# A change to a kernel

A Trainium2 kernel in Tile for eight cores. Each change is traced through the code before it is run; then its result is given, and at the end why.

## The inputs

From the reference program:

~~~python
D_MODEL = 1024
BATCH = 1
SEQ = 1024
DEPTH = 1
SSD_HEADS = 16
SSD_HEAD_DIM = 64
SSD_INNER = SSD_HEADS * SSD_HEAD_DIM
SSD_GROUPS = 2
SSD_STATE = 128
SSD_BC = SSD_GROUPS * SSD_STATE
SSD_CONV = 4
SSD_CONV_DIM = SSD_INNER + 2 * SSD_BC
SSD_CHUNK = 128
DT_MIN = 0.001
DT_MAX = 0.1
ATT_HEADS = 16
ATT_KV_HEADS = 4
ATT_HEAD_DIM = 64
ATT_INNER = ATT_HEADS * ATT_HEAD_DIM
IDX_HEADS = 8
IDX_DIM = 64
TOPK_MAX = 256
Q_BLOCK = 128
MIX_WIDTH = SSD_INNER + ATT_INNER
IN_SPLITS = (SSD_INNER, SSD_CONV_DIM, SSD_HEADS,
             ATT_INNER, ATT_KV_HEADS * ATT_HEAD_DIM, ATT_KV_HEADS * ATT_HEAD_DIM,
             IDX_HEADS * IDX_DIM, IDX_DIM, IDX_HEADS)
D_IN_PROJ = sum(IN_SPLITS)
D_FF = 2816
FFN_CONV = 3
LN_EPS = 1e-5
RMS_EPS = 1e-5
DEEPNORM_ALPHA = (2 * DEPTH) ** 0.25
DEEPNORM_BETA = (8 * DEPTH) ** -0.25
kernel_name = "hymba_ssd_dsa_convffn_deepnorm"
_first_inputs = setup_float32
_narrow_inputs = setup_float32
~~~

The reference program's inputs, by name, type and shape, before any split over the cores:

~~~text
x: bfloat16 [1, 1024, 1024]
w_in: bfloat16 [1, 1024, 4696]
ssd_conv_w: bfloat16 [1, 4, 1536]
ssd_conv_b: bfloat16 [1, 1536]
dt_bias: bfloat16 [1, 16]
a_log: bfloat16 [1, 16]
d_skip: bfloat16 [1, 16]
ssd_norm_g: bfloat16 [1, 1024]
idx_k_norm_g: bfloat16 [1, 64]
idx_k_norm_b: bfloat16 [1, 64]
w_out: bfloat16 [1, 2048, 1024]
ln1_g: bfloat16 [1, 1024]
ln1_b: bfloat16 [1, 1024]
ffn_w_up: bfloat16 [1, 1024, 5632]
ffn_conv_w: bfloat16 [1, 3, 5632]
ffn_conv_b: bfloat16 [1, 5632]
ffn_w_down: bfloat16 [1, 2816, 1024]
ln2_g: bfloat16 [1, 1024]
ln2_b: bfloat16 [1, 1024]
~~~

## The kernel

This version passes the check below. Parts that the changes do not touch are left out, as marked.

~~~python
import concourse.bass as bass
from concourse import mybir
from concourse.libnrt import PhysicalAddress, get_dma_mask_from_physical, logical_to_physical_core_id
from concourse.masks import make_identity
BF = mybir.dt.bfloat16
F32 = mybir.dt.float32
I8 = mybir.dt.int8
I16 = mybir.dt.int16
I32 = mybir.dt.int32
ALU = mybir.AluOpType
ACTF = mybir.ActivationFunctionType
AX = mybir.AxisListType
RG = [list(range(8))]
ALPHA = 2.0 ** 0.25
ALPHA_HI = 1.1875
NEG = -1.0e30
INVIS = -1.875
INVIS_KEY = -0x3FF0
SC_SCALE = 2.0 ** -60
TOPK = 256
DMA_DEPTH = 3
def input_shard_spec():
    return {"x": (None, ("core_a", "core_b", "hbm"), None)}
def kernel(tc, ins, outs):
    nc = tc.nc
    V, S, G, PE, SP = nc.vector, nc.scalar, nc.gpsimd, nc.tensor, nc.sync
# ... lines 27 to 34 left out
    with es:
# ... lines 36 to 40 left out
        psB = es.enter_context(tc.psum_pool(name="psB", bufs=2))
        def ps1(shape, dt=F32, tag="ps1"):
            return psA.tile(shape, dt, name=tag, tag=tag)
        def ps2(shape, dt=F32):
            return psB.tile(shape, dt, name="ps2", tag="ps2")
        def wslot(name="wslot"):
            return wpool.tile([128, 8192], BF, name=name, tag="wslot", bufs=8)
        def f4(name):
            return work.tile([128, 1024], F32, name=name, tag="f4", bufs=3)
        def b2(name, dt=BF):
            return work.tile([128, 1024], dt, name=name, tag="b2", bufs=5)
        class Carve:
            def __init__(self, t):
                self.t, self.o = t, 0
            def take(self, n):
                v = self.t[:, self.o:self.o + n]
                self.o += n
                assert self.o <= 8192
                return v
        ident = const.tile([128, 128], BF, name="ident")
# ... lines 61 to 63 left out
        def sync_after(i, trig):
            tc.add_manual_dep(
                i.ins, trig.ins.name,
                mybir.DependencyInfo(mybir.DependencyClass.Sync, mybir.DependencyReason.DATA),
                reason="bandwidth",
            )
        def order(i, prev):
            tc.add_manual_dep(
                i.ins, prev.ins.name,
                mybir.DependencyInfo(mybir.DependencyClass.NoSync, mybir.DependencyReason.DATA),
                reason="order",
            )
        wq_hist = []
        def wload(dst, src):
            i = SP.dma_start(out=dst, in_=src)
            if wq_hist:
                order(i, wq_hist[-1])
            if len(wq_hist) >= DMA_DEPTH:
                sync_after(i, wq_hist[-DMA_DEPTH])
            wq_hist.append(i)
            return i
        def kview(c0, n):
            return w_in[:, c0:c0 + n].rearrange("(k p) c -> p k c", p=128)
        wA = wslot("wA")[:].rearrange("p (k c) -> p k c", c=1024)
# ... lines 88 to 92 left out
        xr = const.tile([128, 1024], BF, name="xr")
# ... lines 94 to 98 left out
        pid = SP.partition_id()
        pr1 = const.tile([60, 128], BF, name="pr1")
        pr4 = const.tile([24, 128], BF, name="pr4")
        pr2 = const.tile([88, 128], BF, name="pr2")
        pr3 = const.tile([88, 128], BF, name="pr3")
        hb = const.tile([128, 4, 64], BF, name="hb")
        S.dma_start(out=hb[:, 1, :], in_=ins["idx_k_norm_g"][0].partition_broadcast(128))
        S.dma_start(out=hb[:, 2, :], in_=ins["idx_k_norm_b"][0].partition_broadcast(128))
        nhalf = const.tile([128, 1], F32, name="nhalf")
        V.memset(nhalf[:], -0.5)
        warm = work.tile([128, 1], F32, name="warm")
        def preload(func, prevs):
            i = S.activation(warm[:], nhalf[:], func)
            for p in prevs:
                order(i, p)
            return i
        i_pre = preload(ACTF.Exp, [])
        order(S.dma_start(out=pr1[0:48, :], in_=ins["ssd_conv_w"][0].rearrange("j (t p) -> (j t) p", p=128)), i_pre)
        S.dma_start(out=pr1[48:60, :], in_=ins["ssd_conv_b"][0].rearrange("(t p) -> t p", p=128))
        S.dma_start(out=hb[:, 0, 0:16], in_=ins["dt_bias"][0].partition_broadcast(128))
        S.dma_start(out=hb[:, 0, 16:32], in_=ins["a_log"][0].partition_broadcast(128))
        S.dma_start(out=hb[:, 0, 32:48], in_=ins["d_skip"][0].partition_broadcast(128))
        ones1 = const.tile([1, 128], F32, name="ones1")
        V.memset(ones1[:], 1.0)
        onesm = const.tile([128, 128], BF, name="onesm")
        V.memset(onesm[:], 1.0)
        onesf = const.tile([128, 128], F32, name="onesf")
        V.memset(onesf[:], 1.0)
        pidi = const.tile([1, 1], I32, name="pidi")
        vpid = V.partition_id()
        V.store(pidi[:], vpid)
        pidf1 = const.tile([1, 1], F32, name="pidf1")
# ... lines 131 to 133 left out
        pidf = const.tile([128, 1], F32, name="pidf")
        V.tensor_copy(pidf[:], p_pid[:])
        first = const.tile([128, 1], F32, name="first")
        V.tensor_scalar(out=first[:], in0=pidf[:], scalar1=0.5, scalar2=None, op0=ALU.is_ge)
        t128 = const.tile([128, 1], F32, name="t128")
        V.tensor_scalar(out=t128[:], in0=pidf[:], scalar1=128.0, scalar2=None, op0=ALU.mult)
        def rstd(dst, var_ap, scale, eps):
            tmp = work.tile([128, dst.shape[1]], F32, name="rstmp", tag="rstmp%d" % dst.shape[1])
            V.tensor_scalar(out=tmp[:], in0=var_ap, scalar1=scale, scalar2=eps, op0=ALU.mult, op1=ALU.add)
            G.tensor_tensor(out=dst, in0=tmp[:], in1=nhalf[:].to_broadcast([128, dst.shape[1]]), op=ALU.pow)
        def tcols(src, n, name, chained=False):
            p = ps1([128, n], BF)
            i_t = PE.transpose(p[:], src[0:n, :], ident[0:n, 0:n])
            if chained:
                chain(i_t)
            t = const.tile([128, n], F32, name=name)
            S.copy(t[:], p[:])
            return t
        xT = work.tile([128, 1040], BF, name="xT", tag="xt")[:, 0:1024]
        def keep_warm0(n, prev=None):
            p = ps1([128, 512], tag="px")
            for _ in range(n):
                i = PE.matmul(p[:], ident[:], ident[:].unsqueeze(1).to_broadcast([128, 4, 128]), start=True, stop=True)
                if prev is not None:
                    order(i, prev)
            return i
# ... lines 160 to 164 left out
        def xk(k):
            return xT[:, k * 128:(k + 1) * 128]
# ... lines 167 to 170 left out
        LT = LTf.rearrange("p (c l) -> p c l", l=128)
# ... lines 172 to 185 left out
        def allgather(dst, src):
            with tc.collective(replica_groups=RG, shared_outs=[dst], sems=1) as cc:
                (recv,) = cc.sems
                inc = cc.remote_dma_broadcast_einops(dst, src, remote_sem=recv, repeat="R p f -> S p R f")
                cc.wait_inc(recv, inc, acquire=[dst])
                return cc.last_trigger
        def alltoall(dst, src):
            with tc.collective(replica_groups=RG, shared_outs=[dst], sems=1) as cc:
                (recv,) = cc.sems
                inc = cc.remote_dma_broadcast_einops(dst, src, remote_sem=recv, rearrange="R p S f -> S p R f")
                trig = cc.last_trigger
                cc.wait_inc(recv, inc, acquire=[dst])
                return trig
        def exchange(pairs):
            with tc.collective(replica_groups=RG, shared_outs=[d for d, _ in pairs], sems=len(pairs)) as cc:
                incs = [cc.remote_dma_broadcast_einops(d, a, remote_sem=sm, rearrange="R p S f -> S p R f") for (d, a), sm in zip(pairs, cc.sems)]
                for (d, _), n, sm in zip(pairs, incs, cc.sems):
                    cc.wait_inc(sm, n, acquire=[d])
        p_ki = ps1([128, 72])
        for k in range(8):
            i_kim = PE.matmul(p_ki[:], xk(k), wKW[:, k, :], start=(k == 0), stop=(k == 7))
        wi = const.tile([128, 8], F32, name="wi")
        V.tensor_copy(wi[:], p_ki[:, 64:72])
        st = work.tile([128, 6], F32, name="st")
        mv = work.tile([128, 2], F32, name="mv")
        V.bn_stats(st[:], p_ki[:, 0:64])
        V.bn_aggr(mv[:], st[:])
        dsend = const.tile([128, 8, 4], BF, name="dsend")
        drecv = const.tile([128, 8, 4], BF, name="drecv")
# ... lines 215 to 218 left out
        rki = work.tile([128, 1], F32, name="rki")
        rstd(rki[:], mv[:, 1:2], 1.0, 1e-5)
        V.tensor_copy(dsend[:, :, 0:2], p_dt[:])
        V.tensor_tensor(out=dsend[:, :, 2:4], in0=p_dt[:], in1=dsend[:, :, 0:2], op=ALU.subtract)
        kin = work.tile([128, 64], F32, name="kin")
        V.tensor_scalar(out=kin[:], in0=p_ki[:, 0:64], scalar1=mv[:, 0:1], scalar2=rki[:], op0=ALU.subtract, op1=ALU.mult)
        V.tensor_tensor(out=kin[:], in0=kin[:], in1=hb[:, 1, :], op=ALU.mult)
        ki2 = work.tile([128, 2, 64], BF, name="ki2")
        V.tensor_tensor(out=ki2[:], in0=kin[:].unsqueeze(1).to_broadcast([128, 2, 64]),
                        in1=hb[:, 2, :].unsqueeze(1).to_broadcast([128, 2, 64]), op=ALU.add)
        p_kt = ps1([128, 128], BF)
        i_kt = PE.transpose(p_kt[:], ki2[:].rearrange("p a b -> p (a b)"), ident[:])
        ki_send = const.tile([128, 128], BF, name="ki_send")
        i_ki = V.tensor_copy(ki_send[:], p_kt[:])
        kiT = const.tile([128, 8, 128], BF, name="kiT", tag="t2a")
        early = work.tile([128, 4096], BF, name="early", tag="c8")
# ... lines 235 to 239 left out
        pcx = const.tile([128, 5], F32, name="pcx")
        G.tensor_copy(pcx[:].unsqueeze(2), pc1[:].rearrange("p (j t) -> p j t", t=12)[:, :, bass.ds(gp, 1)])
        with tc.collective(replica_groups=RG, shared_outs=[xTall, kiT[:], drecv[:]], sems=3) as cc:
            sem_x, sem_k, sem_d = cc.sems
            inc_k = cc.remote_dma_broadcast_einops(kiT[:], ki_send[:], remote_sem=sem_k, repeat="R p f -> S p R f")
            inc_d = cc.remote_dma_broadcast_einops(drecv[:], dsend[:], remote_sem=sem_d, rearrange="R p S f -> S p R f")
            inc_x = cc.remote_dma_broadcast_einops(xTall, xT, remote_sem=sem_x, repeat="R p f -> S p R f")
            trig_x = cc.last_trigger
            cc.wait_inc(sem_k, inc_k, acquire=[kiT[:]])
            cc.wait_inc(sem_d, inc_d, acquire=[drecv[:]])
            for i in list(range(4, 20)) + list(range(4)):
                j, t = i % 4, i // 4
                wcol = pc1[:, j * 12 + 7 + t:j * 12 + 8 + t] if t else pcx[:, j:j + 1]
                i_pool = G.tensor_scalar(out=dcv[:, i, :], in0=ident[:], scalar1=wcol, scalar2=1.0, op0=ALU.mult, op1=ALU.mult)
                order(i_pool, trig_x)
            wait_x = cc.wait_inc(sem_x, inc_x, acquire=[xTall])
            order(wait_x, i_pool)
        order(G.tensor_scalar(out=xTh[:, :, 0:3], in0=xTall[:, bass.ds(gprev, 1), :].rearrange("p o (k f) -> p (o k) f", f=128)[:, :, 125:128],
                              scalar1=first[:], scalar2=1.0, op0=ALU.mult, op1=ALU.mult), wait_x)
        dtx = work.tile([128, 8, 2], F32, name="dtx")
# ... lines 260 to 262 left out
        dta = work.tile([128, 16], F32, name="dta")
        dtm = work.tile([128, 16], F32, name="dtm")
        alog = work.tile([128, 2], F32, name="alog")
# ... lines 266 to 268 left out
        i_pool = G.tensor_scalar(out=dtm[:], in0=dtx, scalar1=0.0, scalar2=1.0, op0=ALU.max, op1=ALU.mult)
        def wslice(c0):
            t = wsm.take(1024).rearrange("p (k c) -> p k c", c=128)
            return t, wload(t, w_in[:, bass.ds(c0, 128)].rearrange("(k p) c -> p k c", p=128))
        V.memset(qiz, 0.0)
        p_qi = ps1([128, 4, 128], tag="px")
        for ct in range(4):
            for k in range(8):
                i_m = PE.matmul(p_qi[:, ct, :], wA[:, k, 512 + ct * 128:640 + ct * 128], xk(k), start=(k == 0), stop=(k == 7))
                if ct == 0 and k == 0:
                    order(i_m, i_kt)
        i_qz = S.copy(qiz[0:64, :, 0, :], p_qi[0:64])
        V.tensor_copy(qiz[64:128, :, 1, :], p_qi[64:128])
        sync_after(wload(wBC[:, 4:8, :], kview(2048, 512)[:, 4:8, :]), i_qz)
        wXS, _ = wslice(1024 + pid * 128)
        wload(wA[:, :, 0:512], kview(3600, 512))
        wQ, _ = wslice(2576 + pid * 128)
        wZ, _ = wslice(pid * 128)
        fcw = ins["ffn_conv_w"][0].rearrange("j (t p) -> (j t) p", p=128)
        SP.dma_start(out=pr4[0:8, :], in_=ins["ln1_g"][0].rearrange("(t p) -> t p", p=128))
# ... lines 289 to 294 left out
        for h in range(8):
            order(V.tensor_scalar(out=dg[:, h * 128:(h + 1) * 128], in0=ident[:], scalar1=wi[:, h:h + 1], scalar2=SC_SCALE, op0=ALU.mult, op1=ALU.mult), i_ki)
        order(V.tensor_scalar(out=cmask, in0=iot[:], scalar1=t128[:], scalar2=INVIS, op0=ALU.is_gt, op1=ALU.mult), i_ki)
        tri = const.tile([128, 128], F32, name="tri")
        i_tri = V.tensor_scalar(out=tri[:], in0=iot[:, 0:128], scalar1=0.0, scalar2=None, op0=ALU.is_ge)
        order(i_tri, i_ki)
        mneg = const.tile([128, 128], BF, name="mneg")
        order(V.tensor_scalar(out=mneg[:], in0=iot[:, 0:128], scalar1=0.0, scalar2=NEG, op0=ALU.is_lt, op1=ALU.mult), i_ki)
        sel = const.tile([48, 16], BF, name="sel")
        order(V.tensor_tensor(out=sel[:], in0=ident[0:48, 0:16], in1=ident[0:48, 16:32], op=ALU.add), i_ki)
        V.tensor_tensor(out=sel[:], in0=sel[:], in1=ident[0:48, 32:48], op=ALU.add)
        aI = const.tile([128, 2, 128], BF, name="aI")
        for e, v in enumerate((ALPHA_HI, ALPHA - ALPHA_HI)):
            order(V.tensor_scalar(out=aI[:, e, :], in0=ident[:], scalar1=v, scalar2=None, op0=ALU.mult), i_ki)
        dD = const.tile([128, 2, 64], BF, name="dD")
        i_dD = V.tensor_tensor(out=dD[:], in0=ident[:].rearrange("p (a d) -> p a d", a=2),
                        in1=hb[:, 0, bass.ds(vpid * 2 + 32, 2)].unsqueeze(2).to_broadcast([128, 2, 64]), op=ALU.mult)
        dd_op = i_dD
# ... lines 313 to 316 left out
        vsend = Cpf[:, 1024:1536].rearrange("p (s f) -> p s f", f=64)
        p_sc = ps2([128, 1024])
        kiTf = kiT[:].rearrange("p r f -> p (r f)")
        pe_last = i_m
        rl = {}
        def chain(i):
            nonlocal pe_last
            order(i, pe_last)
            pe_last = i
        i_ra = i_rv = None
        class Chained:
            def matmul(self, *a, **k):
                i = PE.matmul(*a, **k)
                chain(i)
                return i
            def transpose(self, *a, **k):
                i = PE.transpose(*a, **k)
                chain(i)
                return i
        PC = Chained()
        def idx_qk(h, hf):
            nonlocal i_ra, i_rv
            p_s = ps1([128, 512], tag="ps1" if h % 2 else "px")
            chain(PE.matmul(p_s[:], qiz[:, h // 2, h % 2, :], kiTf[:, hf * 512:(hf + 1) * 512], start=True, stop=True))
            rl[h, hf] = two.tile([128, 1024], BF, name="relu", tag="pT" if hf else "pr")
            if hf == 0:
                i_ra = S.activation(rl[h, hf][:, 0:512], p_s[:], ACTF.Relu)
            else:
                i_rv = V.tensor_scalar(out=rl[h, hf][:, 0:512], in0=p_s[:], scalar1=0.0, scalar2=None, op0=ALU.max)
        for h in range(2):
            for hf in range(2):
                idx_qk(h, hf)
        for h in range(8):
            for hf in range(2):
                chain(PE.matmul(p_sc[:, hf * 512:(hf + 1) * 512], dg[:, h * 128:(h + 1) * 128], rl[h, hf][:, 0:512],
                                start=(h == 0), stop=(h == 7), skip_group_check=True))
                if h < 6:
# ... lines 354 to 356 left out
        V.tensor_tensor(out=scb[:], in0=p_sc[:], in1=cmask, op=ALU.add)
# ... lines 358 to 360 left out
        V.tensor_scalar(out=u[:], in0=raw, scalar1=-1.0, scalar2=-32768.0, op0=ALU.mult, op1=ALU.add)
        order(dd_op, V.tensor_tensor(out=key[:], in0=raw, in1=u[:], op=ALU.max))
        ta = work.tile([128, 1], F32, name="ta")
        cnts = work.tile([128, 15], F32, name="cnts")
        cnt = work.tile([128, 1], F32, name="cnt")
        inc = work.tile([128, 1], F32, name="inc")
        junk = b2("junk")
        V.memset(ta[:], 0.0)
        with tc.high_priority():
            for b in range(14, -1, -1):
                V.tensor_scalar(out=junk[:], in0=key[:], scalar1=ta[:], scalar2=None, op0=ALU.is_ge, op1=ALU.add, accum_out=cnts[:, b:b + 1])
                V.tensor_scalar(out=inc[:], in0=cnts[:, b:b + 1], scalar1=TOPK - 0.5, scalar2=float(2 ** b), op0=ALU.is_ge, op1=ALU.mult)
                V.scalar_tensor_tensor(out=ta[:], in0=inc[:], scalar=-float(2 ** (b - 1)) if b > 0 else -1.0, in1=ta[:], op0=ALU.add, op1=ALU.add)
            need = work.tile([128, 1], F32, name="need")
            nv = work.tile([128, 1], F32, name="nv")
# ... lines 376 to 378 left out
            for hf in range(2):
                sl = slice(hf * 512, (hf + 1) * 512)
                G.tensor_scalar(out=vd[:, sl], in0=key[:, sl], scalar1=ta[:], scalar2=1.0, op0=ALU.subtract, op1=ALU.mult)
            V.tensor_scalar(out=eq[:], in0=key[:], scalar1=ta[:], scalar2=None, op0=ALU.is_equal)
# ... lines 383 to 387 left out
            mb = const.tile([128, 1024], I8, name="mb")
            for hf in range(2):
                sl = slice(hf * 512, (hf + 1) * 512)
                i_cu = V.tensor_tensor_scan(out=cum[:, sl], data0=eq[:, sl], data1=eq[:, sl], initial=cum[:, 511:512] if hf else 0.0, op0=ALU.add, op1=ALU.bypass)
                if hf:
                    order(i_cu, i_mb0)
# ... lines 394 to 396 left out
        xbcT = work.tile([128, 3, 1024], BF, name="xbcT", tag="t6")
        for bi in range(2):
            p_bc = ps1([128, 2, 131], tag="px" if bi else "ps1")
            for g in range(2):
                for k in range(8):
                    PC.matmul(p_bc[:, g, :], wBC[:, k, bi * 256 + g * 128:bi * 256 + (g + 1) * 128], xTh[:, k, :], start=(k == 0), stop=(k == 7))
            S.copy(bco[:, bi * 2:bi * 2 + 2, :], p_bc[:])
        order(S.activation(dta[:], dta[:], ACTF.Exp), i_ra)
        ea_log = work.tile([128, 2], F32, name="ea_log")
        i_m = S.activation(ea_log[:], alog[:], ACTF.Exp)
        order(i_m, i_ra)
        i_ln = S.activation(dta[:], dta[:], ACTF.Ln, bias=1.0)
        order(i_ln, i_m)
        dt = work.tile([128, 16], F32, name="dt")
        G.tensor_tensor(out=dt[:], in0=dtm[:], in1=dta[:], op=ALU.add)
        dtA = work.tile([128, 16], F32, name="dtA")
        G.tensor_tensor(out=dtA[:].rearrange("p (c a) -> p c a", a=2), in0=dt[:].rearrange("p (c a) -> p c a", a=2),
                        in1=ea_log[:].unsqueeze(1).to_broadcast([128, 8, 2]), op=ALU.mult)
        lnd = work.tile([128, 16], F32, name="lnd")
        G.tensor_scalar(out=lnd[:], in0=dt[:], scalar1=1e-30, scalar2=1.0, op0=ALU.max, op1=ALU.mult)
        i_ln = S.activation(lnd[:], lnd[:], ACTF.Ln)
        i_pre = preload(ACTF.Silu, [i_ln])
        def project(w, hf):
            p = ps1([128, 512])
            for k in range(8):
                PC.matmul(p[:], w[:, k, :], xTall[:, hf * 4:(hf + 1) * 4, k * 128:(k + 1) * 128], start=(k == 0), stop=(k == 7))
            return p
        def proj_xs(hf):
            p = project(wXS, hf)
            S.copy(pre[:, 3 + hf * 512:3 + (hf + 1) * 512], p[:])
        p_a = ps2([128, 2, 16])
        PC.matmul(p_a[:, 0, :], tri[:], dtA[:], start=True, stop=True)
        PC.matmul(p_a[:, 1, :], onesf[:], dtA[:], start=True, stop=True)
        acs = work.tile([128, 16], F32, name="acs")
        nacs = work.tile([128, 16], F32, name="nacs")
        V.tensor_copy(nacs[:], p_a[:, 0, :])
        dte = work.tile([128, 16], F32, name="dte")
        V.tensor_tensor(out=dte[:], in0=nacs[:], in1=p_a[:, 1, :], op=ALU.subtract)
        G.tensor_scalar(out=acs[:], in0=nacs[:], scalar1=-1.0, scalar2=1.0, op0=ALU.mult, op1=ALU.mult)
        acs3 = work.tile([128, 48], BF, name="acs3")
        rem = work.tile([128, 16], F32, name="rem")
# ... lines 438 to 441 left out
        nacs2 = work.tile([128, 16], F32, name="nacs2")
        G.tensor_tensor(out=nacs2[:], in0=nacs[:], in1=lnd[:], op=ALU.add)
        proj_xs(0)
        for bi, dst in enumerate((bsend, csend)):
            p_cv = ps1([128, 2, 128], tag="px" if bi else "ps1")
            for g in range(2):
                t = bi * 2 + g
                for j in range(4):
                    PC.matmul(p_cv[:, g, :], dcv[:, 4 + t * 4 + j, :], bco[:, t, j:j + 128], start=(j == 0), stop=(j == 3))
            for g in range(2):
                t = bi * 2 + g
                i_bcs = S.activation(dst[:, g], p_cv[:, g, :].unsqueeze(1).to_broadcast([128, 4, 128]), ACTF.Silu, bias=pc1[:, 56 + t:57 + t])
                order(i_bcs, i_pre)
        acsT = work.tile([48, 128], BF, name="acsT")
        p_at = ps1([48, 128], BF, tag="px")
        PC.transpose(p_at[:], acs3[:], ident[:])
        V.tensor_copy(acsT[:], p_at[:])
        proj_xs(1)
        p_c0 = ps2([128, 1024])
        for hf in range(2):
            for j in range(4):
                PC.matmul(p_c0[:, hf * 512:(hf + 1) * 512], dcv[:, j, :], pre[:, j + hf * 512:j + hf * 512 + 512], start=(j == 0), stop=(j == 3))
        i_sx = S.activation(xbcT[:, 0, :], p_c0[:], ACTF.Silu, bias=pcx[:, 4:5])
        order(i_sx, i_bcs)
        order(S.activation(dte[:], dte[:], ACTF.Exp), i_sx)
        dtw = work.tile([128, 16], F32, name="dtw")
        G.tensor_tensor(out=dtw[:], in0=dte[:], in1=dt[:], op=ALU.mult)
        dec = work.tile([128, 16], F32, name="dec")
        order(S.activation(dec[:], p_a[:, 1, :], ACTF.Exp, scale=-1.0), i_sx)
        G.memset(dec[:, 0:2], 0.0)
        dec8 = work.tile([128, 1024], F32, name="dec8", tag="r1")
        G.tensor_copy(dec8[:].rearrange("p (a d c) -> p a d c", a=2, c=8),
                      dec[:].rearrange("p (c a) -> p a c", a=2).unsqueeze(2).to_broadcast([128, 2, 64, 8]))
        qT = const.tile([128, 1024], BF, name="qT")
        def proj_q(hf):
            p = project(wQ, hf)
            return S.activation(qT[:, hf * 512:(hf + 1) * 512], p[:], ACTF.Copy, scale=-(2.0 ** -64))
        exps = []
        def exps_c(a):
            for c4 in range(2):
                p_e = ps1([128, 4, 128], tag="px")
                for cc in range(4):
                    ca = (c4 * 4 + cc) * 2 + a
                    PC.matmul(p_e[:, cc, :], sel[:, ca:ca + 1].to_broadcast([48, 128]), acsT[:], start=True, stop=True)
                exps.append(S.activation(Ex[:, a, c4 * 512:(c4 + 1) * 512], p_e[:].rearrange("p a b -> p (a b)"), ACTF.Exp))
        def exps_l(q4):
            p_l = ps1([128, 4, 128], tag="px")
            PC.matmul(p_l[:], ident[:], mneg[:].unsqueeze(1).to_broadcast([128, 4, 128]), start=True, stop=False, skip_group_check=True)
            for hh in range(4):
                PC.matmul(p_l[:, hh, :], sel[:, q4 * 4 + hh:q4 * 4 + hh + 1].to_broadcast([48, 128]), acsT[:], start=False, stop=True, skip_group_check=True)
            for hh in range(4):
                h = q4 * 4 + hh
                exps.append(S.activation(LT[:, h, :], p_l[:, hh, :], ACTF.Exp, bias=nacs2[:, h:h + 1]))
        def rows(dst, t):
            p_t = ps1([128, 8, 128], BF, tag="px")
            for c in range(8):
                PC.transpose(p_t[:, c, :], xbcT[:, t, c * 128:(c + 1) * 128], ident[:])
            S.copy(dst, p_t[:].rearrange("p a b -> p (a b)"))
        def cb_rows(c4):
            p_cb = ps1([128, 4, 128], tag="px")
            for cc in range(4):
                sl = slice((c4 * 4 + cc) * 128, (c4 * 4 + cc + 1) * 128)
                PC.matmul(p_cb[:, cc, :], xbcT[:, 1, sl], xbcT[:, 2, sl], start=True, stop=True)
            S.copy(cbT[:, c4 * 4:(c4 + 1) * 4, :], p_cb[:])
        LT4 = LT.rearrange("p (c a) l -> p c a l", a=2)
        exps_c(0)
        zs = const.tile([128, 1024], BF, name="zs", tag="t2b")
        p_z = ps2([128, 1024])
        def proj_z(hf):
            for k in range(8):
                PC.matmul(p_z[:, hf * 512:(hf + 1) * 512], wZ[:, k, :], xTall[:, hf * 4:(hf + 1) * 4, k * 128:(k + 1) * 128], start=(k == 0), stop=(k == 7))
# ... lines 513 to 518 left out
        tz = f4("tz")
        S.activation(tz[:], p_z[:], ACTF.Tanh, scale=0.5)
        p_k = ps1([128, 2, 128])
        for t in range(2):
            for k in range(8):
                PC.matmul(p_k[:, t, :], wA[:, k, t * 128:(t + 1) * 128], xk(k), start=(k == 0), stop=(k == 7))
        for t in range(2):
            for hh in range(2):
                S.copy(ksend[:, t * 4 + hh * 2:t * 4 + hh * 2 + 2, :], p_k[hh * 64:(hh + 1) * 64, t, :].unsqueeze(1).to_broadcast([64, 2, 128]))
        p_v = ps1([128, 4, 64], tag="px")
        for k in range(8):
            PC.matmul(p_v[:].rearrange("p a b -> p (a b)"), xk(k), wA[:, k, 256:512], start=(k == 0), stop=(k == 7))
        S.copy(vsend.rearrange("p (n s) f -> p n s f", s=2), p_v[:].unsqueeze(2).to_broadcast([128, 4, 2, 64]))
        kT = const.tile([128, 2, 1024], BF, name="kT")
        order(G.memset(kT[64:128, 0, :], 0.0), i_pool)
        order(G.memset(kT[0:64, 1, :], 0.0), i_pool)
        Vt = const.tile([128, 8, 66], BF, name="Vt")
# ... lines 536 to 547 left out
        mall = work.tile([128, 8, 1024], I8, name="mall", tag="c8")
        with tc.collective(replica_groups=RG, shared_outs=[mall[:]], sems=2) as cc:
            halves = [(mall[:, :, hf * 512:(hf + 1) * 512], mb[:, hf * 512:(hf + 1) * 512], cc.sems[hf]) for hf in range(2)]
            incs = [cc.remote_dma_broadcast_einops(d, a, remote_sem=sm, repeat="R p f -> S p R f") for d, a, sm in halves]
            trig_m = cc.last_trigger
            for (d, _, sm), n in zip(halves, incs):
                cc.wait_inc(sm, n, acquire=[d])
        wO = []
        for c in range(2):
# ... lines 557 to 559 left out
            wO.append(t)
        wU, wD = [], []
        def load_up(c):
            nt = 4 if c < 5 else 2
            t = wslot()[:].rearrange("p (k f) -> p k f", f=1024)
            tv = t[:, :, 0:2 * nt * 128].rearrange("p k (b f) -> p k b f", b=2)
            src = w_up.rearrange("(k p) (b f) -> k p b f", p=128, b=2)
            for k in range(8):
                wload(tv[:, k], src[k, :, :, c * 512:c * 512 + nt * 128])
            wU.append(tv)
        def load_dn(c):
            n = 8 if c < 2 else 6
            t = wslot()[:].rearrange("p (k f) -> p k f", f=1024)
            for k in range(0, n, 2):
                wload(t[:, k:k + 2, :], w_dn[(c * 8 + k) * 128:(c * 8 + k + 2) * 128, :].rearrange("(k p) c -> p k c", p=128))
            wD.append(t)
        load_up(0)
        sync_after(wq_hist[-4], trig_m)
# ... lines 578 to 580 left out
        rsum = work.tile([128, 16], F32, name="rsum")
        nmax = work.tile([128, 16], F32, name="nmax")
        yaT = work.tile([128, 8, 128], BF, name="yaT", tag="ys")
# ... lines 584 to 586 left out
        yall = two.tile([128, 8, 2, 64], BF, name="yall", tag="pr")
        a_m, a_s, a_t, a_y, a_p, a_ps = {}, {}, {}, {}, {}, {}
        def att_scores(i):
            p_s = a_ps[i] = ps2([128, 1024])
            for j, a, o in items[i]:
                n = 128 * (j + 1)
                for h0 in range(0, n, 512):
                    h1 = min(n, h0 + 512)
                    PC.matmul(p_s[:, o + h0:o + h1], qT[:, j * 128:(j + 1) * 128], kT[:, a, h0:h1], start=True, stop=True)
        def att_exp(i):
# ... lines 597 to 599 left out
            for j, a, o in items[i]:
                n = 128 * (j + 1)
                c = slice(j * 2 + a, j * 2 + a + 1)
                sl = slice(o, o + n)
                a_m[i] = V.tensor_tensor_reduce(out=sm[:, sl], in0=p_s[:, sl], in1=mall[:, j, 0:n], scale=2.0 ** 61, scalar=3.0e38,
                                                op0=ALU.add, op1=ALU.min, accum_out=nmax[:, c])
                if i == 1:
                    order(a_m[i], a_m["lt"])
                a_m["exp"] = S.activation(pr[:, o * 2:o * 2 + n], sm[:, sl], ACTF.Exp, bias=nmax[:, c], scale=-1.0)
            a_s[i] = pr
        def att_transpose(i):
            pr = a_s.pop(i)
            p_pt = ps1([128, 8, 128], BF, tag="px")
            m = 0
            for j, a, o in items[i]:
                for t in range(j + 1):
                    PC.transpose(p_pt[:, m, :], pr[:, o * 2 + t * 128:o * 2 + (t + 1) * 128], ident[:])
                    m += 1
            pT = two.tile([128, 8, 128], BF, name="pT", tag="pT")
            if i % 2 == 0:
                V.tensor_copy(pT[:, 0:m, :], p_pt[:, 0:m, :])
            else:
                S.copy(pT[:, 0:m, :], p_pt[:, 0:m, :])
            a_t[i] = pT
        def att_values(i):
            pT = a_t.pop(i)
            m = 0
            for j, a, o in items[i]:
                if a == 0:
                    a_p[0] = ps1([128, 2, 66], tag="ps1" if j else "px")
                p_y = a_p[0]
                for t in range(j + 1):
# ... lines 632 to 636 left out
        def att_out(j0, j1, copy):
            p_yt = ps1([128, 8, 128], BF)
            for j in range(j0, j1):
                PC.transpose(p_yt[:, j, :], yall[:, j].rearrange("p a d -> p (a d)"), ident[:])
            return copy(yaT[:, j0:j1, :], p_yt[:, j0:j1, :])
        n_it = len(items)
# ... lines 643 to 655 left out
        for hf in range(2):
            sl = slice(hf * 512, (hf + 1) * 512)
            for a in range(2):
                order(G.tensor_tensor(out=Cp[:, a, sl], in0=Ex[:, a, sl], in1=xbcT[:, 2, sl], op=ALU.mult), trig_m)
        def states(a):
            p_st = ps1([128, 64, 8], tag="px")
            for c in range(8):
                PC.matmul(p_st[:, :, c], brow[:, c * 128:(c + 1) * 128], xw[:, c * 128 + a * 64:c * 128 + (a + 1) * 64], start=True, stop=True)
            i_m = V.tensor_tensor_scan(out=incl[:, a].rearrange("p d c -> p (d c)"), data0=dec8[:, a * 512:(a + 1) * 512],
                                       data1=p_st[:].rearrange("p d c -> p (d c)"), initial=0.0, op0=ALU.mult, op1=ALU.add)
            order(i_m, a_m[0])
        ysend = work.tile([128, 1024], BF, name="ysend", tag="ys")
        def gated_y(hf):
            p_y = ps1([128, 512])
            PC.matmul(p_y[:], dD[:].rearrange("p a d -> p (a d)"), xbcT[:, 0, hf * 512:(hf + 1) * 512], start=True, stop=False, skip_group_check=True)
            for cc in range(4):
                c = hf * 4 + cc
                sl = slice(cc * 128, (cc + 1) * 128)
                for a in range(2):
                    ps = slice(a * 64, (a + 1) * 64)
                    PC.matmul(p_y[ps, sl], xrow[:, c * 128 + a * 64:c * 128 + (a + 1) * 64], LT[:, c * 2 + a, :], start=False, stop=True, skip_group_check=True)
                    if c:
                        PC.matmul(p_y[ps, sl], incl[:, a, :, c - 1], Cp[:, a, c * 128:(c + 1) * 128], start=False, stop=True, skip_group_check=True)
            i_ys = V.scalar_tensor_tensor(out=ysend[:, hf * 512:(hf + 1) * 512], in0=p_y[:], scalar=0.5, in1=zs[:, hf * 512:(hf + 1) * 512], op0=ALU.mult, op1=ALU.mult)
            order(i_ys, a_m[0])
        def att_step(i):
            if i + 2 < n_it:
                att_scores(i + 2)
            if 0 <= i - 1 < n_it:
                att_transpose(i - 1)
            if i + 2 < n_it:
                att_exp(i + 2)
            if 0 <= i - 2 < n_it:
                att_values(i - 2)
# ... lines 690 to 696 left out
        yrS = const.tile([128, 8, 128], BF, name="yrS", tag="t2a")
# ... lines 698 to 702 left out
        rgb = [two.tile([128, 128], F32, name="rgb%d" % g, tag="ub%d" % g, bufs=3) for g in range(2)]
        def ssd_norm():
            p_q = ps1([128, 258])
            for g in range(2):
                for t in range(4):
                    PC.matmul(p_q[:, 256 + g:257 + g], sq[:, (g * 4 + t) * 128:(g * 4 + t + 1) * 128], onesm[:, 0:1], start=(t == 0), stop=(t == 3))
            rg = work.tile([128, 2], F32, name="rg")
            rg2 = work.tile([128, 4], BF, name="rg2")
            rstd(rg[:], p_q[:, 256:258], 1.0 / 512, 1e-5)
            G.tensor_copy(rg2[:, 0:2], rg[:])
            G.tensor_tensor(out=rg2[:, 2:4], in0=rg[:], in1=rg2[:, 0:2], op=ALU.subtract)
            return p_q, rg2
        def ssd_scale(p_q, rg2):
            for g in range(2):
                for h in range(2):
                    PC.matmul(p_q[:, g * 128:(g + 1) * 128], rg2[:, h * 2 + g:h * 2 + g + 1].to_broadcast([128, 128]), ident[:], start=(h == 0), stop=(h == 1))
            for g in range(2):
                S.copy(rgb[g][:], p_q[:, g * 128:(g + 1) * 128])
            for g in range(2):
                gv = gT[:, g * 512:(g + 1) * 512].rearrange("p (r f) -> p r f", f=128)
                G.tensor_tensor(out=gv, in0=gv, in1=rgb[g][:].unsqueeze(1).to_broadcast([128, 4, 128]), op=ALU.mult)
        p_m = []
        def ssd_out(n):
            for _ in range(n):
                hf, t = divmod(o_n[0], 8)
                if t == 0:
                    p_m.append(ps2([128, 512]))
                PC.matmul(p_m[hf][:], gT[:, t * 128:(t + 1) * 128], wO[0][:, t, hf * 512:(hf + 1) * 512], start=(t == 0), stop=False, skip_group_check=True)
                o_n[0] += 1
        o_n = [0]
# ... lines 733 to 748 left out
        att_out(0, 2, V.tensor_copy)
        preload(ACTF.Silu, [i_ya])
        def keep_warm(n):
            p = ps1([128, 512])
            for _ in range(n):
                PC.matmul(p[:], ident[:], wO[1][:, 0, 0:512], start=True, stop=True)
        ssd_out(16 - o_n[0])
        for e in range(2):
            PC.matmul(p_m[1][:], aI[:, e, :], xr[:, 512:1024], start=False, stop=False, skip_group_check=True)
        yrA = const.tile([128, 8, 128], BF, name="yrA", tag="t2b")
        trig_a = alltoall(yrA[:], yaT[:])
        load_up(3)
        sync_after(wq_hist[-8], trig_a)
        lnb = work.tile([128, 4, 1024], BF, name="lnb", tag="c8")
        def load_ln(i, nm):
            wload(lnb[:, i, :], ins[nm][0].partition_broadcast(128))
# ... lines 765 to 771 left out
        load_ln(3, "ln2_b")
        st2 = work.tile([128, 2, 6], F32, name="st2")
        mv2 = work.tile([128, 2], F32, name="mv2")
        for hf in range(2):
            sl = slice(hf * 512, (hf + 1) * 512)
            for t in range(8):
                PC.matmul(p_m[hf][:], yrA[:, t, :], wO[1][:, t, sl], start=False, stop=(t == 7), skip_group_check=True)
            if hf == 0:
                r1 = work.tile([128, 512], F32, name="r1", tag="r1")
                V.scalar_tensor_tensor(out=r1[:], in0=xr[:, sl], scalar=ALPHA, in1=p_m[0][:], op0=ALU.mult, op1=ALU.add)
            V.bn_stats(st2[:, hf, :], p_m[1][:] if hf else r1[:])
        V.bn_aggr(mv2[:], st2[:].rearrange("p a b -> p (a b)"))
        rs1 = work.tile([128, 1], F32, name="rs1")
        rstd(rs1[:], mv2[:, 1:2], 1.0, 1e-5)
        nmr = work.tile([128, 1], F32, name="nmr")
        V.tensor_scalar(out=nmr[:], in0=mv2[:, 0:1], scalar1=rs1[:], scalar2=-1.0, op0=ALU.mult, op1=ALU.mult)
        zn = b2("zn")
        V.tensor_scalar(out=zn[:, 0:512], in0=r1[:], scalar1=mv2[:, 0:1], scalar2=rs1[:], op0=ALU.subtract, op1=ALU.mult)
        S.activation(zn[:, 512:1024], p_m[1][:], ACTF.Identity, scale=rs1[:], bias=nmr[:])
        keep_warm(8)
        hT = work.tile([128, 8, 130], BF, name="hT", tag="xt")
        for hf in range(2):
            p_ht = ps1([128, 4, 128], BF, tag="px" if hf else "ps1")
            for tt in range(4):
                t = hf * 4 + tt
                PC.transpose(p_ht[:, tt, :], zn[:, t * 128:(t + 1) * 128], ident[:])
            if hf:
                keep_warm(4)
            for tt in range(4):
                t = hf * 4 + tt
                if hf:
                    V.tensor_scalar(out=hT[:, t, 2:130], in0=p_ht[:, tt, :], scalar1=pc4[:, t:t + 1], scalar2=pc4[:, 8 + t:9 + t], op0=ALU.mult, op1=ALU.add)
                else:
                    i_hT = S.activation(hT[:, t, 2:130], p_ht[:, tt, :], ACTF.Identity, scale=pc4[:, t:t + 1], bias=pc4[:, 8 + t:9 + t])
        hsend = work.tile([128, 16], BF, name="hsend")
        V.tensor_copy(hsend[:].rearrange("p (a b) -> p a b", b=2), hT[:, :, 128:130])
        hall = work.tile([128, 8, 16], BF, name="hall")
        allgather(hall[:], hsend[:])
        prevcore = (vpid + 7) % 8
        V.tensor_scalar(out=hT[:, :, 0:2], in0=hall[:, bass.ds(prevcore, 1), :].rearrange("p o (a b) -> p (o a) b", b=2),
                        scalar1=first[:], scalar2=None, op0=ALU.mult)
        hrow = f4("hrow")
        hhl = [b2("hhl%d" % e) for e in range(2)]
        h_ops = [(0, 0), (0, 1), (1, 0), (0, 2), (1, 1), (0, 3), (1, 2), (1, 3)]
        aT = work.tile([128, 22, 128], BF, name="aT", tag="t6")
        p_f = [ps2([128, 512]) for _ in range(2)]
        def cw(j, t):
            i = j * 44 + t
            return pc2[:, i:i + 1] if i < 88 else pc3[:, i - 88:i - 87]
        def down(i, hf):
            PE.matmul(p_f[hf][:], aT[:, i, :], wD[i // 8][:, i % 8, hf * 512:(hf + 1) * 512], start=(i == 0), stop=(i == 21))
        p_us = {}
        def conv_gate(i):
            p_u = p_us[i]
            us = []
            for bb in range(2):
                t = bb * 22 + i
                ub = two.tile([128, 128], F32, name="ub%d" % bb, tag="ub%d" % bb, bufs=3)
                S.activation(ub[:], p_u[bb][:, 2:130], ACTF.Identity, scale=cw(2, t), bias=pc3[:, 44 + t:45 + t])
                us.append(ub)
            for bb in range(2):
                t = bb * 22 + i
                for e in (1, 0):
                    V.scalar_tensor_tensor(out=us[bb][:], in0=p_u[bb][:, e:e + 128], scalar=cw(e, t), in1=us[bb][:], op0=ALU.mult, op1=ALU.add)
            sg = two.tile([128, 128], F32, name="sg", tag="sg")
            S.activation(sg[:], us[0][:], ACTF.Silu)
            i_a = G.tensor_tensor(out=aT[:, i, :], in0=sg[:], in1=us[1][:], op=ALU.mult)
            if 4 <= i < 12:
                n, q = h_ops[i - 4]
                sl = slice(q * 256, (q + 1) * 256)
                i_h = G.tensor_tensor(out=hrow[:, sl], in0=hrow[:, sl] if n else zn[:, sl], in1=lnb[:, n, sl], op=ALU.add if n else ALU.mult)
                order(i_h, i_a)
                if n:
                    S.activation(hhl[0][:, sl], hrow[:, sl], ACTF.Copy, scale=ALPHA)
                    V.scalar_tensor_tensor(out=hhl[1][:, sl], in0=hrow[:, sl], scalar=ALPHA, in1=hhl[0][:, sl], op0=ALU.mult, op1=ALU.subtract)
        for i in range(22):
            p_t = ps1([128, 2, 130], tag="px" if i % 2 else "ps1")
            p_u = [p_t[:, 0, :], p_m[0][:, 0:130] if i == 21 else p_t[:, 1, :]]
            for bb in range(2):
                for k in range(8):
                    if i < 2:
                        PE.matmul(p_u[bb][:, 2:130], wU[i // 4][:, k, bb, (i % 4) * 128:(i % 4 + 1) * 128], hT[:, k, 2:130], start=(k == 0), stop=(k == 7))
                        continue
                    PE.matmul(p_u[bb], wU[i // 4][:, k, bb, (i % 4) * 128:(i % 4 + 1) * 128], hT[:, k, :], start=(k == 0), stop=(k == 7))
            p_us[i] = p_u
            if i == 0:
                continue
            if i == 1:
                for ii in range(2):
                    for bb in range(2):
                        for k in range(8):
                            PE.matmul(p_us[ii][bb][:, 0:2], wU[0][:, k, bb, ii * 128:(ii + 1) * 128], hT[:, k, 0:2], start=(k == 0), stop=(k == 7))
                conv_gate(0)
            conv_gate(i)
            if i >= 4:
                down(i - 4, 0)
                down(i - 4, 1)
        for hf in range(2):
            for e in range(2):
                PE.matmul(p_f[hf][:], ident[:], hhl[e][:, hf * 512:(hf + 1) * 512], start=False, stop=False)
        for hf in range(2):
            for i in range(18, 22):
                down(i, hf)
        st3 = work.tile([128, 2, 6], F32, name="st3")
        mv3 = work.tile([128, 2], F32, name="mv3")
        for hf in range(2):
            sl = slice(hf * 512, (hf + 1) * 512)
            V.bn_stats(st3[:, hf, :], p_f[hf][:])
        V.bn_aggr(mv3[:], st3[:].rearrange("p a b -> p (a b)"))
        rs2 = work.tile([128, 1], F32, name="rs2")
        rstd(rs2[:], mv3[:, 1:2], 1.0, 1e-5)
        r2 = work.tile([128, 1024], F32, name="r2", tag="r1")
        zo = b2("zo")
        nm2 = work.tile([128, 1], F32, name="nm2")
        zh = b2("zh")
        for c0, hf in ((0, 0), (256, 0)):
            V.scalar_tensor_tensor(out=r2[:, c0:c0 + 256], in0=p_f[hf][:, c0:c0 + 256], scalar=mv3[:, 0:1], in1=lnb[:, 2, c0:c0 + 256], op0=ALU.subtract, op1=ALU.mult)
        V.tensor_scalar(out=nm2[:], in0=mv3[:, 0:1], scalar1=rs2[:], scalar2=-1.0, op0=ALU.mult, op1=ALU.mult)
        S.activation(zh[:, 512:1024], p_f[1][:], ACTF.Identity, scale=rs2[:], bias=nm2[:])
        for c0 in (0, 256):
            V.scalar_tensor_tensor(out=zo[:, c0:c0 + 256], in0=r2[:, c0:c0 + 256], scalar=rs2[:], in1=lnb[:, 3, c0:c0 + 256], op0=ALU.mult, op1=ALU.add)
        V.tensor_tensor(out=zh[:, 512:1024], in0=zh[:, 512:1024], in1=lnb[:, 2, 512:1024], op=ALU.mult)
        V.tensor_tensor(out=zo[:, 512:1024], in0=zh[:, 512:1024], in1=lnb[:, 3, 512:1024], op=ALU.add)
        every = wslot()[:].rearrange("p (d r f) -> p d r f", d=2, r=4)
        cuts = [slice(0, 256), slice(256, 1024)]
        with tc.collective(replica_groups=RG, shared_outs=[every], sems=4) as cc:
            for arm in tc.SwitchCoreId([mybir.EngineType.Pool], n=256):
                rank = arm.logical % 8
                first, phys = arm.logical - rank, lambda lg: logical_to_physical_core_id(lg, arm.node_id_4, trn_type="TRN2")
                root = PhysicalAddress.from_phys(phys(first))
                masks = [get_dma_mask_from_physical(phys(first + r), root.phys) for r in range(8)]
                d, r = divmod(rank, 4)
                for hf in range(2):
                    cc.remote_dma(every[:, d, r, cuts[hf]], zo[:, cuts[hf]], remote_sem=cc.sems[d * 2 + hf], pid=root.pnc, routing_id=root.rid, dma_engine_mask=masks[rank])
                if rank == 0:
                    for d in range(2):
                        for hf in range(2):
                            cc.wait_inc(cc.sems[d * 2 + hf], sum(bin(m).count("1") for m in masks[d * 4:d * 4 + 4]), acquire=[every[:, d, :, cuts[hf]]])
        with tc.If(pid == 0):
            for hf in range(2):
                for d in range(2):
                    SP.dma_start(out=out[0, d * 512:(d + 1) * 512, cuts[hf]].rearrange("(r p) f -> p r f", r=4), in_=every[:, d, :, cuts[hf]])
~~~

## The check

Each version is built for the chip and then run in the instruction-level simulator with its race detector on. The run must end, and the outputs must be finite and agree with the reference within bounds. A version can fail by a data race, a semaphore race, a deadlock, NaN or inf, wrong values, a read of memory that it has not written, or a refusal by the build. The simulator fills memory that was never written with NaN and refuses most reads of bytes that still belong to an earlier tile. Tile gives a tile its slot at its first write; tiles of one tag take their slots in the order in which the code first writes them, while other ready work may be reordered; a deadlock over slots is found when the kernel is built.

## Change 1, to the kernel above

~~~diff
--- before.py
+++ after.py
@@ -814,12 +814,12 @@
         hhl = [b2("hhl%d" % e) for e in range(2)]
         h_ops = [(0, 0), (0, 1), (1, 0), (0, 2), (1, 1), (0, 3), (1, 2), (1, 3)]
         aT = work.tile([128, 22, 128], BF, name="aT", tag="t6")
-        p_f = [ps2([128, 512]) for _ in range(2)]
+        p_f = [ps2([128, 512])[:, :] for _ in range(2)]
         def cw(j, t):
             i = j * 44 + t
             return pc2[:, i:i + 1] if i < 88 else pc3[:, i - 88:i - 87]
         def down(i, hf):
-            PE.matmul(p_f[hf][:], aT[:, i, :], wD[i // 8][:, i % 8, hf * 512:(hf + 1) * 512], start=(i == 0), stop=(i == 21))
+            PC.matmul(p_f[hf], aT[:, i, :], wD[i // 8][:, i % 8, hf * 512:(hf + 1) * 512], start=(i == 0), stop=(i == 21))
         p_us = {}
         def conv_gate(i):
             p_u = p_us[i]
@@ -846,13 +846,13 @@
                     V.scalar_tensor_tensor(out=hhl[1][:, sl], in0=hrow[:, sl], scalar=ALPHA, in1=hhl[0][:, sl], op0=ALU.mult, op1=ALU.subtract)
         for i in range(22):
             p_t = ps1([128, 2, 130], tag="px" if i % 2 else "ps1")
-            p_u = [p_t[:, 0, :], p_m[0][:, 0:130] if i == 21 else p_t[:, 1, :]]
+            p_u = [p_t[:, 0, :], ps1([128, 130])[:, :] if i == 21 else p_t[:, 1, :]]
             for bb in range(2):
                 for k in range(8):
                     if i < 2:
-                        PE.matmul(p_u[bb][:, 2:130], wU[i // 4][:, k, bb, (i % 4) * 128:(i % 4 + 1) * 128], hT[:, k, 2:130], start=(k == 0), stop=(k == 7))
+                        PC.matmul(p_u[bb][:, 2:130], wU[i // 4][:, k, bb, (i % 4) * 128:(i % 4 + 1) * 128], hT[:, k, 2:130], start=(k == 0), stop=(k == 7))
                         continue
-                    PE.matmul(p_u[bb], wU[i // 4][:, k, bb, (i % 4) * 128:(i % 4 + 1) * 128], hT[:, k, :], start=(k == 0), stop=(k == 7))
+                    PC.matmul(p_u[bb], wU[i // 4][:, k, bb, (i % 4) * 128:(i % 4 + 1) * 128], hT[:, k, :], start=(k == 0), stop=(k == 7))
             p_us[i] = p_u
             if i == 0:
                 continue
@@ -860,7 +860,7 @@
                 for ii in range(2):
                     for bb in range(2):
                         for k in range(8):
-                            PE.matmul(p_us[ii][bb][:, 0:2], wU[0][:, k, bb, ii * 128:(ii + 1) * 128], hT[:, k, 0:2], start=(k == 0), stop=(k == 7))
+                            PC.matmul(p_us[ii][bb][:, 0:2], wU[0][:, k, bb, ii * 128:(ii + 1) * 128], hT[:, k, 0:2], start=(k == 0), stop=(k == 7))
                 conv_gate(0)
             conv_gate(i)
             if i >= 4:
@@ -868,10 +868,9 @@
                 down(i - 4, 1)
         for hf in range(2):
             for e in range(2):
-                PE.matmul(p_f[hf][:], ident[:], hhl[e][:, hf * 512:(hf + 1) * 512], start=False, stop=False)
-        for hf in range(2):
-            for i in range(18, 22):
-                down(i, hf)
+                PC.matmul(p_f[hf], ident[:], hhl[e][:, hf * 512:(hf + 1) * 512], start=False, stop=False)
+        for i, hf in ((18, 0), (18, 1), (19, 0), (19, 1), (20, 0), (21, 0), (20, 1), (21, 1)):
+            down(i, hf)
         st3 = work.tile([128, 2, 6], F32, name="st3")
         mv3 = work.tile([128, 2], F32, name="mv3")
         for hf in range(2):
@@ -886,28 +885,29 @@
         zh = b2("zh")
         for c0, hf in ((0, 0), (256, 0)):
             V.scalar_tensor_tensor(out=r2[:, c0:c0 + 256], in0=p_f[hf][:, c0:c0 + 256], scalar=mv3[:, 0:1], in1=lnb[:, 2, c0:c0 + 256], op0=ALU.subtract, op1=ALU.mult)
-        V.tensor_scalar(out=nm2[:], in0=mv3[:, 0:1], scalar1=rs2[:], scalar2=-1.0, op0=ALU.mult, op1=ALU.mult)
-        S.activation(zh[:, 512:1024], p_f[1][:], ACTF.Identity, scale=rs2[:], bias=nm2[:])
         for c0 in (0, 256):
             V.scalar_tensor_tensor(out=zo[:, c0:c0 + 256], in0=r2[:, c0:c0 + 256], scalar=rs2[:], in1=lnb[:, 3, c0:c0 + 256], op0=ALU.mult, op1=ALU.add)
+            if c0 == 0:
+                V.tensor_scalar(out=nm2[:], in0=mv3[:, 0:1], scalar1=rs2[:], scalar2=-1.0, op0=ALU.mult, op1=ALU.mult)
+                S.activation(zh[:, 512:1024], p_f[1][:], ACTF.Identity, scale=rs2[:], bias=nm2[:])
         V.tensor_tensor(out=zh[:, 512:1024], in0=zh[:, 512:1024], in1=lnb[:, 2, 512:1024], op=ALU.mult)
         V.tensor_tensor(out=zo[:, 512:1024], in0=zh[:, 512:1024], in1=lnb[:, 3, 512:1024], op=ALU.add)
         every = wslot()[:].rearrange("p (d r f) -> p d r f", d=2, r=4)
-        cuts = [slice(0, 256), slice(256, 1024)]
-        with tc.collective(replica_groups=RG, shared_outs=[every], sems=4) as cc:
+        cuts = [slice(0, 256), slice(256, 512), slice(512, 1024)]
+        with tc.collective(replica_groups=RG, shared_outs=[every], sems=6) as cc:
             for arm in tc.SwitchCoreId([mybir.EngineType.Pool], n=256):
                 rank = arm.logical % 8
                 first, phys = arm.logical - rank, lambda lg: logical_to_physical_core_id(lg, arm.node_id_4, trn_type="TRN2")
                 root = PhysicalAddress.from_phys(phys(first))
                 masks = [get_dma_mask_from_physical(phys(first + r), root.phys) for r in range(8)]
                 d, r = divmod(rank, 4)
-                for hf in range(2):
-                    cc.remote_dma(every[:, d, r, cuts[hf]], zo[:, cuts[hf]], remote_sem=cc.sems[d * 2 + hf], pid=root.pnc, routing_id=root.rid, dma_engine_mask=masks[rank])
+                for hf in range(3):
+                    cc.remote_dma(every[:, d, r, cuts[hf]], zo[:, cuts[hf]], remote_sem=cc.sems[d * 3 + hf], pid=root.pnc, routing_id=root.rid, dma_engine_mask=masks[rank])
                 if rank == 0:
                     for d in range(2):
-                        for hf in range(2):
-                            cc.wait_inc(cc.sems[d * 2 + hf], sum(bin(m).count("1") for m in masks[d * 4:d * 4 + 4]), acquire=[every[:, d, :, cuts[hf]]])
+                        for hf in range(3):
+                            cc.wait_inc(cc.sems[d * 3 + hf], sum(bin(m).count("1") for m in masks[d * 4:d * 4 + 4]), acquire=[every[:, d, :, cuts[hf]]])
         with tc.If(pid == 0):
-            for hf in range(2):
+            for hf in range(3):
                 for d in range(2):
                     SP.dma_start(out=out[0, d * 512:(d + 1) * 512, cuts[hf]].rearrange("(r p) f -> p r f", r=4), in_=every[:, d, :, cuts[hf]])
~~~

### Trace

1. The hunks, in order.
- `p_f` becomes two access patterns `ps2([128, 512])[:, :]` (tag ps2, pool psB, 2 slots). `down` issues through `PC`.
- Iteration 21's second up-projection output moves from `p_m[0][:, 0:130]` to `ps1([128, 130])[:, :]`. All up-projection matmuls go through `PC`.
- The two-column halo matmuls go through `PC`.
- The `hhl` matmuls go through `PC`, and the last eight `down` calls are reordered.
- `nm2` and the `zh` activation move between the two `zo` halves.
- `cuts` grows from 2 to 3, `sems` from 4 to 6, and the send, wait and store loops from 2 to 3 trips.

2. What `PC` adds. `PC.matmul` calls `chain(i)`, which is `order(i, pe_last)`, a NoSync edge to the previous chained TensorE instruction. `pe_last` enters this region from `PC.transpose(p_ht...)` and `keep_warm(4)`. Every edge points backwards in code order, so the edges alone form no cycle. Only a slot or a load that needs a later matmul could close one.

3. Does the chain deadlock on ps2? `p_m[0]` and `p_m[1]` hold both slots. `p_f[0]` is first written by `down(0, 0)` at i = 4. Had iteration 21 still written `p_m[0]`, the chained `down(0, 0)` would need that slot while its release sat 17 iterations later in the chain. The diff removes that use. The remaining accessors of `p_m[0]` are its accumulation and the `r1` operation. Those of `p_m[1]` are its accumulation, `V.bn_stats` and the `S.activation` into `zn`. All precede `hT`, on which every up-projection depends. Both slots are therefore free without any matmul after i = 4.

4. Tags ps1 and px. Even i takes ps1 and odd i takes px. At i = 21, `p_t` takes px and the new tile takes ps1 after i = 20's tile. The psA slot count is in a left-out line. With two slots, the new tile needs i = 18's tile back, and `conv_gate(18)` has its operations written before. With one slot it would need i = 20's, whose `conv_gate(20)` is also written before i = 21's matmuls. Before halo, i = 0 holds ps1 and i = 1 holds px, one of each. No count leads to waiting on a later matmul.

5. Is the new tile fully written? For i = 21 the branch is `PC.matmul(p_u[bb], ..., hT[:, k, :], start=(k == 0), ...)`, over 130 columns and 8 steps. `conv_gate(21)` reads columns 2:130, 1:129 and 0:128, all inside. The tile is 520 bytes, below the 2 KiB bank, and fp32, as the Trainium skill on PSUM requires of a matmul output.

6. Accumulation bits. For i = 0 and 1, the main groups finish columns 2:130 of each half before the halo groups start at 0:2. A later `start` clears bank bits but not data, per the Trainium skill on PSUM, and no group accumulates into the finished columns again. For `p_f`, each hf has its own 2-bank slot. `down(0, hf)` starts it, then 1 to 17 add, then two `hhl` matmuls with `start=False`, then 18 to 21. The list `(18,0),(18,1),(19,0),(19,1),(20,0),(21,0),(20,1),(21,1)` holds each pair once, and i = 21 is last in each hf. The chain fixes that order, and the Trainium skill on TensorE says matmuls run in program order.

7. Does the chain block on weights? `down(0, ·)` now stands between i = 4's and i = 5's up matmuls, so `wD[0]` must land then. The order of some loads is left out. The wslot tiles live in this phase are two `wO`, six `wU` and three `wD`, 11 over 8 slots, so at most three need a release from inside this set. `wO[0]` and `wO[1]` have their last readers before `hT` is written (`ssd_out`, the output projection, `keep_warm`). `wU[0]` has its last reader at i = 3. `wU[0]` comes back before `down(0, 0)`, so a serial load queue in any of these orders still gets through, provided up group 0 itself is loaded first, as `load_up(0)` is. `every` is first written after the loop and needs just one more release.

8. Other inputs of `down(i - 4)`. It reads `aT[:, i-4, :]`, produced by `G.tensor_tensor` in `conv_gate(i-4)`. At i = 4 that is `aT[0]`, at i = 12 `aT[8]` with `wD[1]`, at i = 21 `aT[17]` with `wD[2]`. Each gate was written at least four iterations earlier, and needs only its own `p_u`, the ub and sg slots and, from the Pool queue, `lnb` rows 0 and 1. Those rows come through the same load queue as in step 7. The `hhl` matmuls need `h_ops` finished at i = 11. Nothing points forward.

9. Halo wait. The chained `[:, 0:2]` matmuls hold up i = 2 until `hall` arrives. `hsend` needs only `hT[:, :, 128:130]`, which each core forms before i = 0, so no core waits on another's later work.

10. Access patterns in place of tiles. `p_f[hf]` is passed whole to matmul and sliced as `p_f[hf][:, c0:c0 + 256]` and `p_f[1][:]`. A pattern may be sliced again, as `xT` already is by `xk`. The slot is taken at the first write, so building both patterns before the loop holds nothing.

11. Tail. `nm2` follows `rs2` and `mv3` and precedes the `zh` activation. The activation still precedes the two operations on `zh[:, 512:1024]`. `zo[:, 0:256]` reads `r2[:, 0:256]`, written above. Only independent work moved.

12. Collective. Cuts 0:256, 256:512 and 512:1024 tile 1024 columns. The semaphore index `d * 3 + hf` runs 0 to 5 within `sems=6`, and each of the six receives from four senders, one DMA each. The wait total is the sum of mask bits over `masks[d * 4:d * 4 + 4]`, exactly those four. One semaphore serves one (d, cut), so could another transfer's increments satisfy a wait? No, none shares the index. Inside an arm, `for d in range(2)` rebinds `d` only after the sends have used it.

13. Coverage. Rank 0 acquires `every[:, d, :, cuts[hf]]` for all six before the six stores under `tc.If(pid == 0)`. The sent pieces of `zo` are written by the c0 = 0 operation, the c0 = 256 operation and the last `tensor_tensor`. Six semaphores are small beside 256 per core; the builder's own allotment is not visible.

14. Weighing. The riskiest new point is the chained `down(0, 0)` needing a ps2 slot during the loop. It closes on `ps1([128, 130])[:, :] if i == 21`, which removes the late use of `p_m[0]`. The load queue is the remaining uncertainty, because its order is partly left out, but the count in step 7 leaves no forward wait. The forecast is that the version passes.

Verdict before the run: it passes the check (chance of passing: 88 in 100).

### Result

The version passed the check.

## Why change 1 passed

A near version deadlocked:

~~~text
concourse.bass_interp.DeadlockException: Deadlock detected!
Tile ps2_1418 (needed by I-1593, InstMatmult from kernel.py::329) is waiting for a slot of tag 'ps2' (without tag= or offset=, a tile's tag is its name) of pool 'psB' (bufs=2); all of that tag's slots are held by ps2_1219, ps2_1417.
Tile wslot_2152 (needed by I-2153, InstRemoteDMABroadcastHostgenTriggerAnt from kernel.py::897) is waiting for a slot of tag 'wslot' (without tag= or offset=, a tile's tag is its name) of pool 'w' (bufs=8); all of that tag's slots are held by wslot_1299, wslot_1311, wslot_1320, wslot_1325, wslot_1334, wslot_824, wslot_833, wslot_842.
[cut]
~~~

From that version to this one (the hunks that bear on the fault; 3 others are left out):

~~~diff
--- before.py
+++ after.py
@@ -847,5 +847,5 @@
         for i in range(22):
             p_t = ps1([128, 2, 130], tag="px" if i % 2 else "ps1")
-            p_u = [p_t[:, 0, :], p_m[0][:, 0:130] if i == 21 else p_t[:, 1, :]]
+            p_u = [p_t[:, 0, :], ps1([128, 130])[:, :] if i == 21 else p_t[:, 1, :]]
             for bb in range(2):
                 for k in range(8):
~~~

The riskiest place is the first chained use of the ps2 slots. `PC.matmul` orders every matmul behind the previous chained one, and psB has `bufs=2`. `p_f[1]` can take a slot only once `p_m[0]` is finished with. The line that keeps it right is `ps1([128, 130])[:, :] if i == 21`: with it, the last access to `p_m[0]` is the `r1` operation, before `hT`.

The near version chained the same matmuls but kept `p_m[0][:, 0:130] if i == 21`. Its message says `ps2_1418` waits while `ps2_1219` and `ps2_1417` hold both slots. Likely these are `p_f[1]`, `p_m[0]` and `p_f[0]`, the last having taken the slot of `p_m[1]`. `down(0, 1)` then waits for `p_m[0]`, whose last use at i = 21 is chained behind `down(0, 1)`. The wslot line, for the tile of the final send, likely follows from that stall.

The kernel before the change also used `p_m[0]` at i = 21, but its `PE.matmul` calls there carried no chain, so the up matmuls could run ahead of the waiting `down`. The deciding rule, a slot freed only after the tile's last access plus the chain, comes from the code and the message. The build found the deadlock, so nothing reached a chip.

The trace in hindsight. Step 3 decided it, with `p_m[0]` freed before the loop.

Step 3 is false in "the chained `down(0, 0)` would need that slot": `p_f[0]` can take the slot of `p_m[1]`, and the message shows one ps2 tile blocked, likely `p_f[1]`, so `down(0, 1)`. Step 14 carries it on: it names `down(0, 0)` as the matmul that the late use of `p_m[0]` would hold up, where `down(0, 1)` is the one.

Step 8 is false in "at least four iterations earlier": `conv_gate(0)` is called in trip 1 and `down(0, ...)` in trip 4, three apart.

Step 7 is false in "before `hT` is written": `keep_warm(4)` reads `wO[1]` and stands after the hf = 0 writes of `hT`, though still before every up-projection matmul, so its count holds.

Step 7 also rested on a partly left-out load order and step 4 on an unprinted psA slot count. The pass settles both for the build and simulator, as well as the six-semaphore allotment of step 13.

To carry over. When unordered TensorE instructions are put on one ordered chain, check for each tile first written in it that the slot's previous tile has no access later in the chain, counting which of the slots is truly free.
